# A change to a kernel

A Trainium2 kernel in raw Bass. Each change is traced through the code before it is run; then its result is given, and at the end why.

## The inputs

From the reference program:

~~~python
D_MODEL = 2048
BATCH = 1
SEQ = 256
DEPTH = 1
GRID_W = 64
CTX_LEN = 256
F_WIDTH = D_MODEL // 2
F_GROUPS = 4
F_GW = F_WIDTH // F_GROUPS
M_HEADS = 8
M_WIDTH = D_MODEL // 2
M_DV = M_WIDTH // M_HEADS
M_DK = M_DV // 2
QK_WIDTH = 2 * M_HEADS * M_DK
N_GATES = 4 * M_HEADS
PROJ_WIDTH = F_WIDTH + QK_WIDTH + M_WIDTH + M_WIDTH + N_GATES
MIX_WIDTH = F_WIDTH + M_WIDTH
CHUNK = 64
CONV_K = 3
N_KEYS = 128
N_EXPERTS = N_KEYS * N_KEYS
PEER_HEADS = 8
PEER_TOPK = 16
PEER_QDIM = 256
PEER_BLOCK = 128
N_MOD = 6
EPS = 1e-6
kernel_name = 'hybrid_fnet_mlstm_peer_dit'
_drawn_inputs = setup_inputs
def setup_inputs(seed: int = 0) -> dict:
    key = jax.random.key(seed)
    ks = jax.random.split(key, 20)
    nrm = lambda k, shape, s: jax.random.normal(k, shape, jnp.float32) * s
    L, D = DEPTH, D_MODEL
    f_bias = jnp.linspace(3.0, 6.0, M_HEADS, dtype=jnp.float32)
    i_bias = jnp.zeros((M_HEADS,), jnp.float32)
    gate_base = jnp.concatenate([i_bias, f_bias, i_bias, f_bias])
    return {
        'x': nrm(ks[0], (BATCH, SEQ, D), 1.0),
        'c': nrm(ks[1], (BATCH, D), 1.0),
        'ctx': nrm(ks[2], (BATCH, CTX_LEN, D), 1.0),
        'c_ctx': nrm(ks[3], (D,), 1.0),
        'w_mod': nrm(ks[4], (L, D, N_MOD * D), 0.5 * D ** -0.5),
        'b_mod': nrm(ks[5], (L, N_MOD * D), 0.02),
        'g_norm_mix': 1.0 + nrm(ks[6], (L, D), 0.02),
        'g_norm_ffn': 1.0 + nrm(ks[7], (L, D), 0.02),
        'w_in': nrm(ks[8], (L, D, PROJ_WIDTH), D ** -0.5),
        'b_gate': gate_base + nrm(ks[9], (L, N_GATES), 0.1),
        'conv_qk': nrm(ks[10], (L, CONV_K, CONV_K, QK_WIDTH), 1.0 / CONV_K),
        'g_fourier': 1.0 + nrm(ks[11], (L, F_WIDTH), 0.02),
        'g_mlstm': 1.0 + nrm(ks[12], (L, M_WIDTH), 0.02),
        'w_out': nrm(ks[13], (L, MIX_WIDTH, D), MIX_WIDTH ** -0.5),
        'w_query': nrm(ks[14], (L, D, PEER_HEADS * PEER_QDIM), D ** -0.5),
        'sub_keys': nrm(ks[15], (L, PEER_HEADS, 2, N_KEYS, PEER_QDIM // 2), (PEER_QDIM // 2) ** -0.5),
        'expert_u': nrm(ks[16], (L, N_EXPERTS, D), D ** -0.5),
        'expert_v': nrm(ks[17], (L, N_EXPERTS, D), 1.0),
        'g_final': 1.0 + nrm(ks[18], (D,), 0.02),
    }
def setup_inputs(seed=0):
    import zlib
    import numpy as np
    out = dict(_drawn_inputs(seed))
    spreads = {}
    factors = {'g_norm_mix': 3.939,
     'g_fourier': 46.945,
     'g_mlstm': 74.277,
     'g_final': 23.292,
     'g_norm_ffn': 12.7}
    for name, (base, spread) in spreads.items():
        noise = np.random.default_rng([zlib.crc32(name.encode()), seed]).standard_normal(out[name].shape)
        drawn = base * np.exp(spread * noise) if base else spread * noise
        out[name] = __import__('jax').numpy.asarray(drawn.astype(out[name].dtype))
    for name, factor in factors.items():
        out[name] = (out[name] * factor).astype(out[name].dtype)
    return out
~~~

## The kernel

This version passes the check below. Parts that the changes do not touch are left out, as marked.

~~~python
from contextlib import ExitStack
import numpy as np
import concourse.bass as bass
from concourse import mybir
from concourse.alu_op_type import AluOpType as ALU
F32 = mybir.dt.float32
U32 = mybir.dt.uint32
ACT = mybir.ActivationFunctionType
AX_X = mybir.AxisListType.X
P = 128
D = 2048
KB = D // P
T = 256
TB = T // P
GRID_W = 64
ROWS = T // GRID_W
CH = 512
KH = KB // 2
FW = D // 2
FG = 4
GW = FW // FG
MH = 8
DV = 128
DK = 64
EPS = 1e-6
PH = 8
NK = 128
TOPK = 16
FAR = -1e30
LOWEST = -3e38
FN_BANKS = ((0, 1), (5, 6))
REDUCE_BEHIND = [3, 5, 7, 11, 15, 17, 19, 21, 24, 26]
J0 = 4
PICK_STEPS = 24
C_ID = 0
C_DFT = C_ID + P
C_MASK = C_DFT + 2 * CH
C_IOTA = C_MASK + 2 * P
C_ONE = C_IOTA + 16
C_EPS = C_ONE + 32
C_ZERO = C_EPS + 1
C_ALL = C_ZERO + P + 15
V_C = 0
V_B = 32
V_G = 64
V_CONV = 80
V_ALL = V_CONV + 72
W_IN_CHUNKS = [3, 2, 4, 5, 0, 1, 6, 7]
GATE_ROWS = [0, 64, 32, 96]
NG = 104
MODB = 16
MODB_EARLY, MODB_LATE = 2, 12
def constants():
    c = np.zeros((P, C_ALL), np.float32)
    c[:, C_ID:C_ID + P] = np.eye(P)
    for b in range(2):
        a = 2 * np.pi * ((np.outer(b * P + np.arange(P), np.arange(T))) % T) / T
        c[:, C_DFT + b * CH:C_DFT + b * CH + T] = np.cos(a)
        c[:, C_DFT + b * CH + T:C_DFT + (b + 1) * CH] = np.sin(a)
    s, j = np.meshgrid(np.arange(P), np.arange(P), indexing="ij")
    c[:, C_MASK:C_MASK + P] = np.where(s <= j, 0.0, FAR)
    c[:, C_MASK + P:C_MASK + 2 * P] = np.where(s >= j, 0.0, FAR)
    c[:, C_IOTA:C_IOTA + 16] = np.arange(16)
    c[:, C_ONE:C_ONE + 32] = 1.0
    c[:, C_EPS] = EPS
    return c
def build(nc, x, c, ctx, c_ctx, w_mod, b_mod, g_norm_mix, g_norm_ffn, w_in, b_gate, conv_qk,
          g_fourier, g_mlstm, w_out, w_query, sub_keys, expert_u, expert_v, g_final, consts, out):
    with ExitStack() as stack:
        def sb(name, shape, dt=F32):
            return stack.enter_context(nc.sbuf_tensor(name, shape, dt))
        def sem(name):
            return stack.enter_context(nc.semaphore(name))
        ps = stack.enter_context(nc.psum_tensor("ps", [P, 8, CH], F32))
        ring = sb("ring", [P, 8, D])
        A = sb("A", [P, TB, D])
        B = sb("B", [P, TB, D])
        H = sb("H", [P, KB, CH])
        KT = sb("KT", [P, 4, 2 * T])
        QT = sb("QT", [P, 4, T])
        VX = sb("VX", [P, 4, MH, DV + 1])
        modrow = sb("modrow", [P, D])
        gy = sb("gy", [P, D])
        K = sb("K", [P, C_ALL])
        wg = sb("wg", [P, KB, NG])
        acc = sb("acc", [P, 2, CH])
        qh = sb("qh", [P, 2, 4, T])
        vec = sb("vec", [P, V_ALL])
        shT = sb("shT", [P, 2, KB])
        gT = sb("gT", [P, 2, KB])
        gsb = sb("gsb", [NG, 2 * T])
        t1 = sb("t1", [40, 2 * T])
        t2 = sb("t2", [40, 2 * T])
        negm = sb("negm", [40, T])
        bg = sb("bg", [NG, 1])
        uT = sb("uT", [P, 6, 40])
        st = sb("st", [P, 64])
        small = sb("small", [P, 16])
        ident = K[:, C_ID:C_ID + P]
        ones32 = K[:, C_ONE:C_ONE + 32]
        eps = K[:, C_EPS:C_EPS + 1]
        zeros = K[:, C_ZERO:C_ZERO + P]
        dft = K[:, C_DFT:C_DFT + 2 * CH].rearrange("p (b n) -> p b n", b=2)
        flat = lambda t: t[:].rearrange("p a b -> p (a b)")
        ringf, Hf, KTf, QTf = flat(ring), flat(H), flat(KT), flat(QT)
        VXf = VX[:].rearrange("p a b c -> p (a b c)")
        W = [ringf[:, i * KH * CH:(i + 1) * KH * CH].rearrange("p (k n) -> p k n", k=KH)
             for i in range(4)]
        rows = flat(acc)[0:32, 0:3 * P]
        moda = VXf[0:2, 0:2 * D]
        conv_rows = QTf[0:9, 0:2 * CH]
        kraw = B[:, 0, :].rearrange("p (j t) -> p j t", j=4)
        qraw = B[:, 1, 0:4 * T].rearrange("p (j t) -> p j t", j=4)
        wexp = B[:, 0, :].rearrange("p (d s j) -> p d s j", d=2, s=4)
        hm = B[:, 1, :].rearrange("p (b n) -> p b n", b=2)
        pts = Hf[:, 6144:8192].rearrange("p (r b n) -> p r b n", r=2, b=2)
        tmp = ringf[:, 0:4 * D]
        yT = Hf[:, 0:4096].rearrange("p (k t) -> p k t", k=KB)
        ga1, sh2 = Hf[:, 4096:6144], Hf[:, 6144:8192]
        ga2 = KTf[:, 0:D]
        g2 = VXf[:, 0:D]
        h2T = yT
        keys_raw = gy[:].rearrange("p (h n) -> p h n", h=2 * PH)
        keysT = modrow[:].rearrange("p (h n) -> p h n", h=2 * PH)
        sc = Hf[:, 4096:8192]
        xtmp = QTf[:, 0:2 * CH]
        stage = QTf[:, 0:2 * NK]
        cand, work = QTf[:, 256:512], QTf[:, 512:768]
        siu, pos, half = (QTf[:, a:z].bitcast(U32) for a, z in ((768, 800), (800, 816), (816, 832)))
        halff, sv, si = QTf[:, 832:848], QTf[:, 848:880], QTf[:, 880:912]
        top, sel, eflt = QTf[:, 912:928], QTf[:, 928:960], QTf[:, 960:976]
        topd, dots, wgt, act_t, soft = (VXf[:, D + 256 * i:D + 256 * (i + 1)] for i in range(5))
        sums = VXf[:, D + 1280:D + 1296]
        eidx = flat(acc)[:, 0:256].bitcast(U32)
        wgf = flat(wg)
        diag = wgf[:, 0:4 * P].rearrange("p (s n) -> p s n", s=4)
        slot_idx = wgf[:, 4 * P:4 * P + 8].bitcast(U32)
        names = """picked pick_step sums_inv ld_const ld_c ld_rows ld_x ld_ctx ld_wg ld_bg ld_gy ld_bm
        ld_x2 ld_gffn ld_keys ld_gfin wg_zero modrow_zero silu_c vec_psum vec_ready moda_free
        modcol_psum mod_ready ssq std rstd xn_ready xT_psum ht_act ht_dve w_free m_free modb_red
        modb_free proj_free gates_psum abs_ready ln_ready thr_in thr_ready u_ready uT_psum
        uT_ready kconv qconv k_ready q_ready ones_v fn1_done fn1_free fn2_done fn2_free s_done
        diag_in exp_done p_done num_done num_free y_ready yT_psum yT_ready bc_psum bc_free
        g2_ready o_sig hsq out_free x1_ready ssq2 std2 h2_ready h2T_psum h2T_ready keys_psum
        keys_ready q_free score_psum score_ready u_free pair_free dots_ready gelu_done wgt_ready
        diag_ready copied ssq3 std3 final_ready stored dve act""".split()
        S = {n: sem(n) for n in names}
        w_ld = [sem(f"w_ld{i}") for i in range(2)]
        m_ld = [sem(f"m_ld{i}") for i in range(2)]
        u_ld = [sem(f"u_ld{i}") for i in range(4)]
        v_ld = [sem(f"v_ld{i}") for i in range(4)]
        def chain(engine, name):
            count = [0]
            def link(ins):
                count[0] += 1
                ins.then_inc(S[name], 1)
                engine.wait_ge(S[name], count[0])
            return link
        def dve_chain(engine):
            def steps(n):
                count = [0]
                def step(ins):
                    count[0] += 1
                    assert count[0] <= PICK_STEPS
                    ins.then_inc(S["pick_step"], 1)
                    engine.wait_ge(S["pick_step"], n * PICK_STEPS + count[0])
                return step
            return steps
        block = stack.enter_context(nc.Block())
        @block.sync
        def _(sp):
            sp.dma_start(K[:], consts).then_inc(S["ld_const"], 16)
            def load(piece, src, kh, n0):
                sp.dma_start(W[piece % 2], src[kh * KH * P:(kh + 1) * KH * P, n0].rearrange(
                    "(k p) n -> p k n", p=P)).then_inc(w_ld[piece % 2], 16)
            wm, wi = w_mod[0], w_in[0]
            for kh in range(2):
                load(kh, wm, kh, bass.ds(0, CH))
            sp.dma_start(A[:], x[0].rearrange("(b p) d -> p b d", p=P)).then_inc(S["ld_x"], 16)
            sp.dma_start(B[:], ctx[0].rearrange("(b p) d -> p b d", p=P)).then_inc(S["ld_ctx"], 16)
            with sp.Fori(1, 8) as n:
                for kh in range(2):
                    sp.wait_ge(S["w_free"], n * 2 + (kh - 1))
                    load(kh, wm, kh, bass.ds(n * CH, CH))
            for i, n in enumerate(W_IN_CHUNKS):
                for kh in range(2):
                    sp.wait_ge(S["w_free"], 16 + 2 * i + kh - 1)
                    load(kh, wi, kh, bass.ds(n * CH, CH))
            sp.wait_ge(S["y_ready"], 1)
            for base, src in ((32, w_out[0]), (40, w_query[0])):
                with sp.Fori(0, 4) as n:
                    for kh in range(2):
                        sp.wait_ge(S["w_free"], n * 2 + (base + kh - 1))
                        load(kh, src, kh, bass.ds(n * CH, CH))
            for b in range(TB):
                sp.wait_ge(S["final_ready"], b + 1)
                sp.dma_start(out[0, b * P:(b + 1) * P, :], B[:, b, :]).then_inc(S["stored"], 16)
            sp.wait_ge(S["stored"], 16 * TB)
        @block.gpsimd
        def _(pool):
            nc.gpsimd.memset(wg[:], 0.0).then_inc(S["wg_zero"], 1)
            nc.gpsimd.memset(bg[:], 0.0).then_inc(S["wg_zero"], 1)
            nc.gpsimd.memset(modrow[:], 0.0).then_inc(S["modrow_zero"], 1)
            pool.wait_ge(S["wg_zero"], 2)
            gates0 = 8 * CH
            for g, r in enumerate(GATE_ROWS):
                pool.dma_start(wg[:, :, r:r + MH],
                               w_in[0][:, gates0 + g * MH:gates0 + (g + 1) * MH].rearrange(
                                   "(k p) n -> p k n", p=P)).then_inc(S["ld_wg"], 16)
                pool.dma_start(bg[r:r + MH, :], b_gate[0:1, g * MH:(g + 1) * MH].rearrange(
                    "a n -> n a")).then_inc(S["ld_bg"], 16)
            pool.wait_ge(S["modrow_zero"], 1)
            for r in range(4):
                pool.dma_start(modrow[32 * r:32 * r + 1, :], b_mod[0:1, (2 + r) * D:(3 + r) * D]
                               ).then_inc(S["ld_bm"], 16)
            pool.dma_start(gy[:, 0:FW], g_fourier.to_broadcast([P, FW])).then_inc(S["ld_gy"], 16)
            pool.dma_start(gy[:, FW:D], g_mlstm.to_broadcast([P, FW])).then_inc(S["ld_gy"], 16)
            pool.wait_ge(S["w_free"], 11)
            wm = w_mod[0]
            def load(m, kh):
                pool.dma_start(W[2 + kh], wm[kh * KH * P:(kh + 1) * KH * P,
                                             bass.ds(m * CH + 2 * D, CH)].rearrange(
                    "(k p) n -> p k n", p=P)).then_inc(m_ld[kh], 16)
            for kh in range(2):
                load(0, kh)
            def load_from(m0, m1):
                with pool.Fori(m0, m1) as m:
                    for kh in range(2):
                        pool.wait_ge(S["m_free"], m * 2 + (kh - 1))
                        load(m, kh)
            load_from(1, MODB_LATE + 1)
            pool.wait_ge(S["num_done"], 4 * MH)
            pool.dma_start(g2, g_norm_ffn.to_broadcast([P, D])).then_inc(S["ld_gffn"], 16)
            pool.wait_ge(S["y_ready"], 1)
            pool.dma_start(B[:], x[0].rearrange("(b p) d -> p b d", p=P)).then_inc(S["ld_x2"], 16)
            pool.dma_start(keys_raw, sub_keys[0].rearrange("h p n d -> n (h p) d")
                           ).then_inc(S["ld_keys"], 16)
            load_from(MODB_LATE + 1, MODB)
            pool.wait_ge(S["keys_psum"], 16)
            pool.dma_start(gy[:], g_final.rearrange("(a d) -> a d", a=1).to_broadcast([P, D])
                           ).then_inc(S["ld_gfin"], 16)
            def gather(table, slot, rank, index, count, loaded):
                nc.gpsimd.tensor_copy(index, eidx[:, bass.ds(rank, 1)]).then_inc(S["copied"], 1)
                pool.wait_ge(S["copied"], count)
                pool.nop(nofuse=True)
                nc.gpsimd.indirect_dma_start(
                    ring[:, slot, :], None, table, bass.IndirectOffsetOnAxis(ap=index, axis=0)
                ).then_inc(loaded, 16)
            def gather_u(rank, s, count):
                pool.wait_ge(S["u_free"], rank + 1)
                gather(expert_u[0], 4 + s, rank, slot_idx[:, s:s + 1], count, u_ld[s])
            def gather_v(rank, s, count):
                pool.wait_ge(S["pair_free"], rank + 1)
                gather(expert_v[0], s, rank, slot_idx[:, 4 + s:5 + s], count, v_ld[s])
            quads = TOPK // 4
            pool.wait_ge(S["picked"], 1)
            with pool.Fori(0, quads) as q:
                for s in range(4):
                    gather_u(q * 4 + s, s, q * 4 + (s + 1))
            pool.wait_ge(S["w_free"], 48)
            with pool.Fori(1, TB * PH) as g:
                pool.wait_ge(S["picked"], g + 1)
                pool.nop(nofuse=True)
                with pool.Fori(0, quads) as q:
                    for s in range(4):
                        done = g * 32 + q * 8 + (2 * s - 16)
                        gather_u(g * TOPK + q * 4 + s, s, done + 1)
                        gather_v(g * TOPK + q * 4 + (s - TOPK), s, done + 2)
            with pool.Fori(0, quads) as q:
                for s in range(4):
                    last = (TB * PH - 1) * TOPK
                    gather_v(q * 4 + (last + s), s, q * 4 + (2 * last + TOPK + s + 1))
        @block.scalar
        def _(act):
            link = chain(act, "act")
            nc_a = nc.scalar
            def fnet_out(g):
                act.wait_ge(S["fn2_done"], g + 1)
                for b in range(TB):
                    src = ps[:, (2, 7)[g % 2], b * T:(b + 1) * T]
                    nc_a.copy(A[:, b, g * GW:(g + 1) * GW], src)
                    nc_a.activation(tmp[:, (g * 2 + b) * GW:(g * 2 + b + 1) * GW], src, ACT.Square,
                                    accum_out=st[:, 8 + b * FG + g:9 + b * FG + g]
                                    ).then_inc(S["fn2_free"], 1)
            act.dma_start(rows[0:KB, 0:P], c[0].rearrange("(k p) -> k p", p=P)).then_inc(S["ld_c"], 16)
            act.dma_start(rows[KB:2 * KB, 0:P], c_ctx.rearrange("(k p) -> k p", p=P)
                          ).then_inc(S["ld_c"], 16)
            act.dma_start(rows[0:32, P:2 * P], b_mod[0, 0:2 * D].rearrange("(k p) -> k p", p=P)
                          ).then_inc(S["ld_rows"], 16)
            act.dma_start(rows[0:KB, 2 * P:3 * P], g_norm_mix[0].rearrange("(k p) -> k p", p=P)
                          ).then_inc(S["ld_rows"], 16)
            act.dma_start(conv_rows, conv_qk[0].rearrange("a b n -> (a b) n")
                          ).then_inc(S["ld_rows"], 16)
            act.wait_ge(S["ld_c"], 32)
            nc_a.activation(rows[:, 0:P], rows[:, 0:P], ACT.Silu).then_inc(S["silu_c"], 1)
            act.wait_ge(S["ld_const"], 16)
            for i, (tile, loaded) in enumerate(((B, "ld_ctx"), (A, "ld_x"))):
                act.wait_ge(S[loaded], 16)
                for b in range(TB):
                    o = (2 * i + b) * D
                    nc_a.activation(Hf[:, o:o + D], tile[:, b, :], ACT.Square,
                                    accum_out=st[:, 2 * i + b:2 * i + b + 1]).then_inc(S["ssq"], 1)
            act.wait_ge(S["ssq"], 4)
            nc_a.activation(st[:, 4:8], st[:, 0:4], ACT.Sqrt, bias=eps, scale=1.0 / D
                            ).then_inc(S["std"], 1)
            act.wait_ge(S["mod_ready"], 1)
            for k in range(0, KB, 2):
                act.wait_ge(S["xT_psum"], k + 1)
                for side, c_ in ((0, 1), (1, 0)):
                    cols = slice(side * T, (side + 1) * T)
                    ins = nc_a.activation(H[:, k, cols], ps[:, k % 6, cols], ACT.Identity,
                                          bias=shT[:, c_, k:k + 1], scale=gT[:, c_, k:k + 1])
                ins.then_inc(S["ht_act"], 1)
            act.wait_ge(S["ld_bg"], 64)
            act.wait_ge(S["gates_psum"], 1)
            nc_a.activation(gsb[:], ps[0:NG, 0, :], ACT.Identity, bias=bg[:]
                            ).then_inc(S["proj_free"], 1)
            group = 1
            for i, n in enumerate(W_IN_CHUNKS[:4]):
                act.wait_ge(S["w_free"], 16 + 2 * (i + 1))
                for j in range(4):
                    bank = ps[:, group % 7, :]
                    if n == 3:
                        dst, src = kraw[:, j, :], bank
                    elif n == 2:
                        dst, src = qraw[:, j, :], bank[:, 0:T]
                    else:
                        h0 = (n - 4) * 4
                        dst = VX[:, j, h0:h0 + 4, 0:DV]
                        src = bank.rearrange("p (h d) -> p h d", h=4)
                    nc_a.copy(dst, src).then_inc(S["proj_free"], 1)
                    group += 1
                if n == 2:
                    act.wait_ge(S["abs_ready"], 1)
                    link(nc_a.activation(t2[:], t2[:], ACT.Exp, scale=-1.0))
                    nc_a.activation(t2[:], t2[:], ACT.Ln, bias=K[0:40, C_ONE:C_ONE + 1]
                                    ).then_inc(S["ln_ready"], 1)
            for b in range(4):
                ins = nc_a.activation(VX[:, b, :, DV:DV + 1], K[:, C_ONE:C_ONE + MH].unsqueeze(2),
                                      ACT.Copy)
            ins.then_inc(S["ones_v"], 1)
            for j in range(4):
                act.wait_ge(S["kconv"], j + 1)
                nc_a.activation(KT[:, j, :], KT[:, j, :], ACT.Silu).then_inc(S["k_ready"], 1)
            for j in range(4):
                act.wait_ge(S["qconv"], j + 1)
                nc_a.activation(QT[:, j, :], QT[:, j, :], ACT.Silu).then_inc(S["q_ready"], 1)
            act.wait_ge(S["thr_in"], 1)
            nc_a.activation(t2[:, T:2 * T], t2[:, T:2 * T], ACT.Exp, scale=-1.0
                            ).then_inc(S["thr_ready"], 1)
            act.wait_ge(S["uT_ready"], 1)
            for h in range(MH):
                if h % 2 == 1:
                    i = 4 + h // 2
                    n = W_IN_CHUNKS[i]
                    act.wait_ge(S["w_free"], 16 + 2 * (i + 1))
                    col = n * CH if n < 2 else FW + (n - 6) * CH
                    for b in range(TB):
                        nc_a.copy(A[:, b, col:col + CH], ps[:, 5 + b, :]).then_inc(S["proj_free"], 1)
                act.wait_ge(S["diag_in"], 2 * (h + 1))
                for d in range(2):
                    r = 32 * d + h
                    w = wexp[:, d]
                    mb = ps[:, 2, d * T:(d + 1) * T]
                    for b in range(2):
                        nc_a.activation(w[:, b, :], mb, ACT.Exp, bias=uT[:, b, r:r + 1])
# ... lines 367 to 415 left out
            for n in range(4):
                act.wait_ge(S["w_free"], 40 + 2 * (n + 1))
                for i in range(2):
                    nc_a.copy(qh[:, n % 2, 2 * i:2 * i + 2, :],
                              ps[:, 2 * (n % 2) + i, :].rearrange("p (j t) -> p j t", j=2)
                              ).then_inc(S["q_free"], 1)
                for b in range(TB):
                    act.wait_ge(S["score_psum"], TB * n + b + 1)
                    o = b * 2 * PH * NK + n * CH
                    nc_a.copy(sc[:, o:o + CH], ps[:, 4 + 2 * (n % 2) + b, :]
                              ).then_inc(S["score_ready"], 1)
            with act.Fori(0, TB * PH) as g:
                act.wait_ge(S["dots_ready"], g + 1)
                nc_a.activation(soft[:, bass.ds(g * TOPK, TOPK)], topd[:, bass.ds(g * TOPK, TOPK)],
                                ACT.Exp, accum_out=sums[:, bass.ds(g, 1)])
                nc_a.activation(act_t[:, bass.ds(g * TOPK, TOPK)], dots[:, bass.ds(g * TOPK, TOPK)],
                                ACT.Gelu_apprx_tanh).then_inc(S["gelu_done"], 1)
                act.wait_ge(S["wgt_ready"], g + 1)
                for r in range(TOPK):
                    act.wait_ge(S["pair_free"], g * TOPK + (r + 1))
                    nc_a.activation(diag[:, r % 4, :], ident, ACT.Copy,
                                    scale=wgt[:, bass.ds(g * TOPK + r, 1)]
                                    ).then_inc(S["diag_ready"], 1)
            for b in range(TB):
# ... lines 440 to 444 left out
        def _(pe):
            mm, tr = nc.tensor.matmul, nc.tensor.transpose
            pe.wait_ge(S["ld_const"], 16)
            pe.wait_ge(S["silu_c"], 1)
            pe.wait_ge(S["ld_rows"], 48)
            tr(ps[:, 7, V_C:V_C + 32], rows[:, 0:P], ident[0:32, 0:32])
            tr(ps[:, 7, V_B:V_B + 32], rows[:, P:2 * P], ident[0:32, 0:32])
# ... lines 452 to 456 left out
            pe.wait_ge(S["vec_ready"], 1)
            with pe.Fori(0, 4) as n2:
                for par in range(2):
                    pe.wait_ge(S["moda_free"], n2 * 2 + (par + 1))
                    for kh in range(2):
                        pe.wait_ge(w_ld[kh], n2 * 32 + (16 * par + 16))
                        for k in range(KH):
                            kk = kh * KH + k
                            ins = mm(ps[0:2, par, :], vec[:, kk:32:KB], W[kh][:, k, :],
                                     start=kk == 0, stop=kk == KB - 1)
                        ins.then_inc(S["w_free"], 1)
            pe.wait_ge(S["moda_free"], 2 + 8)
            for j in range(2 * KB):
# ... lines 470 to 485 left out
            def reduce_modb(m):
                pe.wait_ge(S["m_free"], 2 * (m + 1))
                if m >= 1:
                    pe.wait_ge(S["modb_free"], m)
                r = 32 * (m // 4)
                mm(ps[r:r + 32, 7, :], ones32, acc[:, m % 2, :], start=True, stop=True
                   ).then_inc(S["modb_red"], 1)
            def project(i, kh, banks):
                n = W_IN_CHUNKS[i]
                pe.wait_ge(w_ld[kh], 16 * (8 + i + 1))
                for j, number in enumerate(banks):
# ... lines 497 to 510 left out
                    if j == len(banks) - 1:
                        ins.then_inc(S["w_free"], 1)
                    if (step := 8 * i + 4 * kh + j) in REDUCE_BEHIND and i < 4:
                        reduce_modb(MODB_EARLY + REDUCE_BEHIND.index(step))
# ... lines 515 to 570 left out
            def positions(g):
                if g >= 2:
                    pe.wait_ge(S["fn1_free"], 2 * (g - 1))
                for b in range(2):
                    for t in range(TB):
                        ins = mm(ps[:, FN_BANKS[g % 2][b], :],
                                 A[:, t, g * GW + b * P:g * GW + (b + 1) * P], dft[:, t, :],
                                 start=t == 0, stop=t == TB - 1)
                ins.then_inc(S["fn1_done"], 1)
            def channels(g):
                pe.wait_ge(S["fn1_free"], 2 * (g + 1))
                if g >= 2:
                    pe.wait_ge(S["fn2_free"], 2 * (g - 1))
                for t in range(TB):
                    for i in range(4):
                        part, b = i // 2, i % 2
                        ins = mm(ps[:, (2, 7)[g % 2], t * T:(t + 1) * T],
                                 pts[:, g % 2, b, part * T + t * P:part * T + (t + 1) * P],
                                 dft[:, b, part * T:(part + 1) * T], start=i == 0, stop=i == 3)
                ins.then_inc(S["fn2_done"], 1)
# ... lines 591 to 607 left out
            def spread(r, n):
                mm(ps[:, 4 + n, :], K[:, C_ID + r:C_ID + r + 1].to_broadcast([P, P]),
                   modrow[:, n * CH:(n + 1) * CH], start=True, stop=True
                   ).then_inc(S["bc_psum"], 1)
# ... lines 612 to 617 left out
            pe.wait_ge(S["yT_ready"], KB)
            with pe.Fori(0, 2) as n2:
                for par in range(2):
                    for b in range(TB):
                        pe.wait_ge(S["out_free"], n2 * 4 + (2 * par + b + 1))
                    for kh in range(2):
                        pe.wait_ge(w_ld[kh], n2 * 32 + 16 * (16 + par + 1))
                        for b in range(TB):
                            for k in range(KH):
                                kk = kh * KH + k
                                ins = mm(ps[:, 2 * par + b, :], yT[:, kk, b * P:(b + 1) * P],
                                         W[kh][:, k, :], start=kk == 0, stop=kk == KB - 1)
                        ins.then_inc(S["w_free"], 1)
                    pe.wait_ge(S["m_free"], n2 * 4 + 2 * (MODB_LATE + par + 1))
                    pe.wait_ge(S["modb_free"], n2 * 2 + (MODB_LATE + par))
# ... lines 633 to 637 left out
            for n in range(4):
                spread(96, n)
            for i in range(2 * PH):
                tr(ps[:, i // 4, (i % 4) * P:(i % 4 + 1) * P], keys_raw[:, i, :], ident
                   ).then_inc(S["keys_psum"], 1)
# ... lines 643 to 653 left out
            for n in range(4):
                if n >= 2:
                    pe.wait_ge(S["q_free"], 2 * (n - 1))
                for kh in range(2):
                    pe.wait_ge(w_ld[kh], 16 * (20 + n + 1))
                    for j in range(4):
                        for k in range(KH):
                            kk = kh * KH + k
                            ins = mm(ps[:, 2 * (n % 2) + j // 2, (j % 2) * T:(j % 2 + 1) * T],
                                     W[kh][:, k, j * P:(j + 1) * P], h2T[:, kk, :],
                                     start=kk == 0 and j % 2 == 0, stop=kk == KB - 1,
                                     skip_group_check=True)
                    ins.then_inc(S["w_free"], 1)
                pe.wait_ge(S["q_free"], 2 * (n + 1))
                for b in range(TB):
                    if n >= 2:
                        pe.wait_ge(S["score_ready"], TB * (n - 2) + b + 1)
                    for i in range(4):
                        ins = mm(ps[:, 4 + 2 * (n % 2) + b, i * P:(i + 1) * P],
                                 qh[:, n % 2, i, b * P:(b + 1) * P], keysT[:, 4 * n + i, :],
                                 start=True, stop=True)
                    ins.then_inc(S["score_psum"], 1)
            pe.wait_ge(S["score_ready"], 8)
            for b in range(TB):
                for n in range(4):
                    ins = mm(ps[:, 4 * b + n, :], zeros, K[:, 0:CH], start=True, stop=True)
                if b == 0:
                    ins.then_inc(S["pair_free"], 4)
                quads = PH * TOPK // 4
                with pe.Fori(b * quads, (b + 1) * quads) as q:
                    for s in range(4):
                        pe.wait_ge(S["diag_ready"], q * 4 + (s + 1))
# ... lines 686 to 692 left out
        def _(dve):
# ... lines 694 to 722 left out
            for n in range(8):
                dve.wait_ge(S["w_free"], 2 * n + 2)
                v.tensor_copy(moda[:, n * CH:(n + 1) * CH], ps[0:2, n % 2, :]
                              ).then_inc(S["moda_free"], 1)
# ... lines 727 to 747 left out
            def modb_out(m):
                dve.wait_ge(S["modb_red"], m + 1)
                r = 32 * (m // 4)
                row = modrow[r:r + 1, (m % 4) * CH:(m % 4 + 1) * CH]
                v.tensor_tensor(row, ps[r:r + 1, 7, :], row, ALU.add).then_inc(S["modb_free"], 1)
            def conv_k(j):
                taps = vec[:, V_CONV + 9 * (4 + j):V_CONV + 9 * (5 + j)]
                link(v.tensor_scalar(KT[:, j, 0:T], kraw[:, j, 0:T], taps[:, 4:5], None, ALU.mult))
                link(v.scalar_tensor_tensor(out=KT[:, j, 1:T], in0=kraw[:, j, 0:T - 1],
                                            scalar=taps[:, 3:4], in1=KT[:, j, 1:T],
                                            op0=ALU.mult, op1=ALU.add))
                link(v.scalar_tensor_tensor(out=KT[:, j, 0:T - 1], in0=kraw[:, j, 1:T],
                                            scalar=taps[:, 5:6], in1=KT[:, j, 0:T - 1],
                                            op0=ALU.mult, op1=ALU.add))
                conv_grid(KT[:, j, T:2 * T], kraw[:, j, T:2 * T], taps, "kconv")
            def conv_grid(dst, src, taps, done):
                link(v.tensor_scalar(dst, src, taps[:, 4:5], None, ALU.mult))
                d = dst.rearrange("p (r w) -> p r w", r=ROWS)
                s = src.rearrange("p (r w) -> p r w", r=ROWS)
                around = [i for i in range(9) if i != 4]
                for i in around:
# ... lines 769 to 775 left out
                    if i == around[-1]:
                        ins.then_inc(S[done], 1)
                    else:
                        link(ins)
            def gates():
                fg = t1
                dve.wait_ge(S["proj_free"], 1)
                link(v.tensor_copy(fg[:], gsb[64:104, :]))
                link(v.scalar_tensor_tensor(out=t2[:], in0=fg[:], scalar=-1.0, in1=fg[:],
                                            op0=ALU.mult, op1=ALU.max))
                v.tensor_scalar(t1[:], fg[:], 0.0, None, ALU.min).then_inc(S["abs_ready"], 1)
# ... lines 787 to 832 left out
            def diagonals(h):
                dve.wait_ge(S["s_done"], h + 1)
                for d in range(2):
                    for b in range(2):
                        w = wexp[:, d, 2 + b, b * P:(b + 1) * P]
                        ins = v.scalar_tensor_tensor(
                            out=w, in0=ps[:, 2, d * T + b * P:d * T + (b + 1) * P],
                            scalar=uT[:, 2 + b, 32 * d + h:32 * d + h + 1],
                            in1=K[:, C_MASK + d * P:C_MASK + (d + 1) * P], op0=ALU.add, op1=ALU.add)
                    ins.then_inc(S["diag_in"], 1)
# ... lines 843 to 856 left out
            def flat2(ap):
                return ap.rearrange("p s j -> p (s j)")
# ... lines 859 to 893 left out
            dve.wait_ge(S["o_sig"], 1)
            dve.wait_ge(S["ld_gy"], 32)
            for b in range(TB):
                for g in range(FG):
                    a = A[:, b, g * GW:(g + 1) * GW]
                    v.scalar_tensor_tensor(out=a, in0=a, scalar=st[:, 32 + b * FG + g:33 + b * FG + g],
                                           in1=gy[:, g * GW:(g + 1) * GW], op0=ALU.mult, op1=ALU.mult)
                link(v.tensor_tensor(A[:, b, FW:D], A[:, b, FW:D], gy[:, FW:D], ALU.mult))
                for h in range(MH):
                    a = A[:, b, FW + h * DV:FW + (h + 1) * DV]
                    ins = v.scalar_tensor_tensor(out=a, in0=hm[:, b, h * DV:(h + 1) * DV],
                                                 scalar=st[:, 40 + b * MH + h:41 + b * MH + h], in1=a,
                                                 op0=ALU.mult, op1=ALU.mult)
            ins.then_inc(S["y_ready"], 1)
            v.memset(small[:, 1:2], 0.0).then_inc(S["out_free"], 4)
            dve.wait_ge(S["ld_gffn"], 16)
            for n in range(4):
                dve.wait_ge(S["bc_psum"], 8 + n + 1)
                o = g2[:, n * CH:(n + 1) * CH]
                v.scalar_tensor_tensor(out=o, in0=ps[:, 4 + n, :], scalar=1.0, in1=o, op0=ALU.add,
                                       op1=ALU.mult).then_inc(S["g2_ready"], 1)
            dve.wait_ge(S["ld_x2"], 16)
            dve.wait_ge(S["bc_free"], 8)
            dve.wait_ge(S["g2_ready"], 4)
            for n in range(4):
                modb(MODB_LATE + n)
                if n >= 1:
                    modb_out(MODB_LATE + n - 1)
                dve.wait_ge(S["w_free"], 32 + 2 * n + 2)
                for b in range(TB):
                    o = B[:, b, n * CH:(n + 1) * CH]
                    t = xtmp[:, b * CH:(b + 1) * CH]
                    v.tensor_tensor(t, ps[:, 2 * (n % 2) + b, :], ga1[:, n * CH:(n + 1) * CH],
                                    ALU.mult).then_inc(S["out_free"], 1)
                    dve.wait_ge(S["out_free"], 4 + 2 * n + b + 1)
                    v.tensor_tensor(o, o, t, ALU.add).then_inc(S["x1_ready"], 1)
            modb_out(MODB - 1)
            dve.wait_ge(S["std2"], 1)
            link(v.reciprocal(st[:, 4:6], st[:, 2:4]))
            for b in range(TB):
                link(v.scalar_tensor_tensor(out=A[:, b, :], in0=B[:, b, :], scalar=st[:, 4 + b:5 + b],
                                            in1=g2, op0=ALU.mult, op1=ALU.mult))
                v.tensor_tensor(A[:, b, :], A[:, b, :], sh2, ALU.add).then_inc(S["h2_ready"], 1)
            v.memset(small[:, 3:4], 0.0).then_inc(S["u_free"], 4)
            iota = K[:, C_IOTA:C_IOTA + TOPK]
            steps = dve_chain(dve)
            def pick(g, n):
                step = steps(n)
                def top16(values, indices, src, scratch):
                    dve.nop(nofuse=True)
                    step(v.max(values[:, 0:8], src))
                    dve.nop(nofuse=True)
                    v.max_index(indices[:, 0:8], values[:, 0:8], src)
                    step(v.match_replace(scratch, values[:, 0:8], src, LOWEST))
                    dve.nop(nofuse=True)
                    step(v.max(values[:, 8:16], scratch))
                    dve.nop(nofuse=True)
                    return v.max_index(indices[:, 8:16], values[:, 8:16], scratch)
                grid = [P, TOPK, TOPK]
                sq = lambda t: t.rearrange("p (a c) -> p a c", a=TOPK)
                step(v.tensor_copy(stage, sc[:, bass.ds(g * (2 * NK), 2 * NK)]))
                for p_ in range(2):
                    ins = top16(sv[:, 16 * p_:16 * p_ + 16], siu[:, 16 * p_:16 * p_ + 16],
                                stage[:, p_ * NK:(p_ + 1) * NK], work[:, p_ * NK:(p_ + 1) * NK])
                step(ins)
                v.tensor_copy(si, siu)
                step(v.tensor_tensor(sq(cand), sv[:, 0:16].unsqueeze(2).to_broadcast(grid),
                                     sv[:, 16:32].unsqueeze(1).to_broadcast(grid), ALU.add))
                step(top16(top, pos, cand, work))
                for p_ in range(2):
                    op, k = (ALU.logical_shift_right, 4) if p_ == 0 else (ALU.bitwise_and, 15)
                    step(v.tensor_scalar(half, pos, k, None, op))
                    step(v.tensor_copy(halff, half))
                    step(v.tensor_tensor(sq(work), halff.unsqueeze(2).to_broadcast(grid),
                                         iota.unsqueeze(1).to_broadcast(grid), ALU.is_equal))
                    step(v.tensor_tensor(sq(work), sq(work), si[:, 16 * p_:16 * p_ + 16].unsqueeze(1)
                                         .to_broadcast(grid), ALU.mult))
                    step(v.reduce_sum(sel[:, p_ * 16:(p_ + 1) * 16], sq(work), AX_X))
                step(v.scalar_tensor_tensor(out=eflt, in0=sel[:, 0:16], scalar=float(NK),
                                            in1=sel[:, 16:32], op0=ALU.mult, op1=ALU.add))
                v.tensor_tensor(topd[:, bass.ds(g * TOPK, TOPK)], top,
                                top[:, 0:1].to_broadcast([P, TOPK]), ALU.subtract)
                v.tensor_copy(eidx[:, bass.ds(g * TOPK, TOPK)], eflt).then_inc(S["picked"], 1)
                dve.wait_ge(S["picked"], n + 1)
            def dot(g, b):
                for r in range(TOPK):
                    s = r % 4
                    dve.wait_ge(u_ld[s], g * 64 + 16 * (r // 4 + 1))
                    v.scalar_tensor_tensor(
                        out=ring[:, 4 + s, :], in0=ring[:, 4 + s, :], scalar=1.0, in1=A[:, b, :],
                        op0=ALU.mult, op1=ALU.mult,
                        accum_out=dots[:, bass.ds(g * TOPK + r, 1)]).then_inc(S["u_free"], 1)
                dve.wait_ge(S["u_free"], g * TOPK + (TOPK + 4))
                v.memset(small[:, 2:3], 0.0).then_inc(S["dots_ready"], 1)
                dve.wait_ge(S["gelu_done"], g + 1)
                v.reciprocal(small[:, 1:2], sums[:, bass.ds(g, 1)]).then_inc(S["sums_inv"], 1)
                dve.wait_ge(S["sums_inv"], g + 1)
                v.scalar_tensor_tensor(
                    out=wgt[:, bass.ds(g * TOPK, TOPK)], in0=act_t[:, bass.ds(g * TOPK, TOPK)],
                    scalar=small[:, 1:2], in1=soft[:, bass.ds(g * TOPK, TOPK)],
                    op0=ALU.mult, op1=ALU.mult).then_inc(S["wgt_ready"], 1)
            dve.wait_ge(S["score_ready"], 1)
            pick(0, 0)
            pick(1, 1)
            for b, g0, g1 in ((0, 0, PH), (1, PH, 2 * PH - 2)):
                with dve.Fori(g0, g1) as g:
                    dot(g, b)
                    dve.wait_ge(S["score_ready"], 8)
                    pick(g + 2, g + 2)
            with dve.Fori(2 * PH - 2, 2 * PH) as g:
                dot(g, 1)
            dve.wait_ge(S["ld_gfin"], 16)
            for b in range(TB):
                dve.wait_ge(S["pair_free"], 4 + P * (b + 1))
                for n in range(4):
                    t = ring[:, 4 + b, n * CH:(n + 1) * CH]
                    ins = v.tensor_tensor(t, ps[:, 4 * b + n, :], ga2[:, n * CH:(n + 1) * CH], ALU.mult)
                link(ins)
                v.tensor_tensor(B[:, b, :], B[:, b, :], ring[:, 4 + b, :], ALU.add
                                ).then_inc(S["ssq3"], 1)
                dve.wait_ge(S["std3"], b + 1)
                link(v.reciprocal(st[:, 4 + b:5 + b], st[:, 2 + b:3 + b]))
                v.scalar_tensor_tensor(out=B[:, b, :], in0=B[:, b, :], scalar=st[:, 4 + b:5 + b],
                                       in1=gy[:], op0=ALU.mult, op1=ALU.mult
                                       ).then_inc(S["final_ready"], 1)
INPUTS = ["x", "c", "ctx", "c_ctx", "w_mod", "b_mod", "g_norm_mix", "g_norm_ffn", "w_in", "b_gate",
          "conv_qk", "g_fourier", "g_mlstm", "w_out", "w_query", "sub_keys", "expert_u", "expert_v",
          "g_final"]
def kernel(**inputs):
    from concourse import bacc
    from concourse.bass_utils import run_bass_kernel_spmd
    nc = bacc.Bacc("TRN2", target_bir_lowering=False, num_devices=1)
    arrays = {f"in_{n}": np.ascontiguousarray(inputs[n]) for n in INPUTS}
    arrays["in_consts"] = constants()
    args = [nc.dram_tensor(n, a.shape, mybir.dt.from_np(a.dtype), kind="ExternalInput").ap()
            for n, a in arrays.items()]
    out = nc.dram_tensor("out_x", (1, T, D), F32, kind="ExternalOutput").ap()
    build(nc, *args, out)
    result = run_bass_kernel_spmd(nc, [arrays], core_ids=[0])
    return result.results[0]["out_x"]
~~~

## The check

Each version is built for the chip and then run in the instruction-level simulator with its race detector on. The run must end, and the outputs must be finite and agree with the reference within bounds. A version can fail by a data race, a semaphore race, a deadlock, NaN or inf, wrong values, a read of memory that it has not written, or a refusal by the build. The simulator fills memory that was never written with NaN and refuses most reads of bytes that still belong to an earlier tile.

## Change 1, to the kernel above

~~~diff
--- before.py
+++ after.py
@@ -31,6 +31,7 @@
 FN_BANKS = ((0, 1), (5, 6))
 REDUCE_BEHIND = [3, 5, 7, 11, 15, 17, 19, 21, 24, 26]
 J0 = 4
+LAG = 2
 PICK_STEPS = 24
 C_ID = 0
 C_DFT = C_ID + P
@@ -174,14 +175,19 @@
                 sp.dma_start(W[piece % 2], src[kh * KH * P:(kh + 1) * KH * P, n0].rearrange(
                     "(k p) n -> p k n", p=P)).then_inc(w_ld[piece % 2], 16)
             wm, wi = w_mod[0], w_in[0]
+            sp.wait_ge(S["ld_c"], 32)
+            sp.wait_ge(S["ld_rows"], 48)
             for kh in range(2):
                 load(kh, wm, kh, bass.ds(0, CH))
+            def load_moda(n0, n1):
+                with sp.Fori(n0, n1) as n:
+                    for kh in range(2):
+                        sp.wait_ge(S["w_free"], n * 2 + (kh - 1))
+                        load(kh, wm, kh, bass.ds(n * CH, CH))
+            load_moda(1, 3)
             sp.dma_start(A[:], x[0].rearrange("(b p) d -> p b d", p=P)).then_inc(S["ld_x"], 16)
             sp.dma_start(B[:], ctx[0].rearrange("(b p) d -> p b d", p=P)).then_inc(S["ld_ctx"], 16)
-            with sp.Fori(1, 8) as n:
-                for kh in range(2):
-                    sp.wait_ge(S["w_free"], n * 2 + (kh - 1))
-                    load(kh, wm, kh, bass.ds(n * CH, CH))
+            load_moda(3, 8)
             for i, n in enumerate(W_IN_CHUNKS):
                 for kh in range(2):
                     sp.wait_ge(S["w_free"], 16 + 2 * i + kh - 1)
@@ -202,6 +208,7 @@
             nc.gpsimd.memset(bg[:], 0.0).then_inc(S["wg_zero"], 1)
             nc.gpsimd.memset(modrow[:], 0.0).then_inc(S["modrow_zero"], 1)
             pool.wait_ge(S["wg_zero"], 2)
+            pool.wait_ge(S["w_free"], 2)
             gates0 = 8 * CH
             for g, r in enumerate(GATE_ROWS):
                 pool.dma_start(wg[:, :, r:r + MH],
@@ -253,23 +260,24 @@
                 pool.wait_ge(S["pair_free"], rank + 1)
                 gather(expert_v[0], s, rank, slot_idx[:, 4 + s:5 + s], count, v_ld[s])
             quads = TOPK // 4
-            pool.wait_ge(S["picked"], 1)
-            with pool.Fori(0, quads) as q:
-                for s in range(4):
-                    gather_u(q * 4 + s, s, q * 4 + (s + 1))
+            for g in range(LAG):
+                pool.wait_ge(S["picked"], g + 1)
+                with pool.Fori(0, quads) as q:
+                    for s in range(4):
+                        gather_u(q * 4 + (g * TOPK + s), s, q * 4 + (g * TOPK + s + 1))
             pool.wait_ge(S["w_free"], 48)
-            with pool.Fori(1, TB * PH) as g:
+            with pool.Fori(LAG, TB * PH) as g:
                 pool.wait_ge(S["picked"], g + 1)
                 pool.nop(nofuse=True)
                 with pool.Fori(0, quads) as q:
                     for s in range(4):
-                        done = g * 32 + q * 8 + (2 * s - 16)
+                        done = g * (2 * TOPK) + q * 8 + (2 * s - LAG * TOPK)
                         gather_u(g * TOPK + q * 4 + s, s, done + 1)
-                        gather_v(g * TOPK + q * 4 + (s - TOPK), s, done + 2)
-            with pool.Fori(0, quads) as q:
+                        gather_v(g * TOPK + q * 4 + (s - LAG * TOPK), s, done + 2)
+            left = (TB * PH - LAG) * TOPK
+            with pool.Fori(0, LAG * quads) as q:
                 for s in range(4):
-                    last = (TB * PH - 1) * TOPK
-                    gather_v(q * 4 + (last + s), s, q * 4 + (2 * last + TOPK + s + 1))
+                    gather_v(q * 4 + (left + s), s, q * 4 + (TB * PH * TOPK + left + s + 1))
         @block.scalar
         def _(act):
             link = chain(act, "act")
~~~

### Trace

1. Hunks in order.
 - Hunk 1 adds the constant `LAG = 2`.
 - Hunk 2 (sync) adds waits on `ld_c` >= 32 and `ld_rows` >= 48 before the first weight loads. It splits the `w_mod` loop into `load_moda(1, 3)` and `load_moda(3, 8)`, with the A and B loads between them. It touches W[0], W[1], A, B, `w_ld`, `w_free`, `ld_x`, `ld_ctx`.
 - Hunk 3 (Pool) adds `pool.wait_ge(S["w_free"], 2)` before the gate-weight loads into `wg` and `bg`.
 - Hunk 4 (Pool) gathers `expert_u` rows for groups 0 and 1 up front. It then runs groups 2..15 with `gather_v` two groups behind `gather_u`, and ends with a tail of 2*quads trips. It touches ring slots 0..7, `slot_idx`, `copied`, `u_free`, `pair_free`, `u_ld`, `v_ld`, `picked`.

2. Sync waits: can `ld_c` and `ld_rows` be reached with nothing from sync? The ACT queue issues the `rows` and `conv_rows` loads (two on `ld_c` = 32, three on `ld_rows` = 48) before its first wait. Both totals are full, so each wait means all of those DMAs have landed. No dependence on sync; closed.

3. `load_moda(1, 3)`: n=1 waits `w_free` >= 1 and 2; n=2 waits 3 and 4. PE produces two per chunk. The PE waits for chunks 0 and 1 are `moda_free` >= 1 and >= 2, and `pe.wait_ge(S["moda_free"], 2 + 8)` after eight DVE copies puts the starting credit at 2. So `w_free` = 4 needs W loads already issued plus `vec_ready`. The lines that produce `vec_ready` are left out; nothing printed ties it to A or B. `load_moda(3, 8)` continues with n=3: 5 and 6, up to n=7: 13 and 14. The next wait is 16+0+0-1 = 15, as before. The sequence of pieces on W[0] and W[1] is unchanged, so `w_ld` counts hold.

4. ACT meets `ld_ctx` later than before, but before that it has already issued Silu with `silu_c`, which PE needs. So PE does not wait on A or B for the first two chunks, and this order makes no printed cycle.

5. Pool's `w_free` >= 2 is met once PE finishes chunk 0. PE needs `ld_const`, `silu_c`, `ld_rows`, `vec_ready`, `moda_free` and `w_ld`; none of the printed ones comes from Pool's later loads. `modrow_zero` and `wg_zero` were incremented before the new wait. The consumers of `ld_wg`, `ld_bg` and `ld_bm` merely start later. `w_free` only rises, and only PE's in-order matmuls raise it, so a >= 2 wait has one meaning.

6. Hunk 4, `copied` counts. Group 0 uses 1..16 and group 1 uses 17..32. In the loop at g=2, q=0, s=0, `done` = 2*32 + 0 + (0 - 32) = 32, so the waits are 33 and 34. At g=15, q=3, s=3, `done` = 480 + 24 + (6 - 32) = 478, with waits 479 and 480. The tail has `left` = 14*16 = 224 and a first count of 256+224+1 = 481; its last trip (q=7, s=3) is 28+480+3+1 = 512. The ranks of v run 0..223 in the loop and 224..255 in the tail. The counts are exact.

7. Memory reuse for the early u gathers. Slots 4..7 are refilled only after `u_free` >= rank+1, and rank 16 wants 17, meaning dot(0) r=12 has finished with slot 4. `picked` >= 2 guards `eidx` for group 1. v gathers into slots 0..3 stay behind `w_free` >= 48. No conflict appears here.

8. Progress: is there enough credit for Pool to run two groups ahead when it interleaves one u with one v on one queue? The credit rules are these:
 - `gather_u(rank)` needs `u_free` >= rank+1. `u_free` starts at 4 and each dot rank adds 1.
 - `dot(g)` ends with `dve.wait_ge(S["gelu_done"], g + 1)`, so ranks of dot(g+1) come only after ACT's Gelu for g.
 - ACT, for each g, runs exp and Gelu, waits for `wgt_ready`, then issues sixteen diagonals, each after `pair_free` >= g*16+r+1, before it reaches g+1.
 - `pair_free` starts at 4. The PE lines that consume the v rows are partly left out, but the final DVE wait `4 + P * (b + 1)` gives one increment per rank, and `diag_ready` paces PE rank by rank.

9. First trips. Pool gathers u ranks 0..3 on the initial credit. dot(0) frees as it goes, reaching `u_free` = 20, and ranks up to 19 follow. ACT does Gelu for group 0 with no v needed, `gelu_done` = 1, and DVE finishes dot(0) and pick(2). ACT then issues diagonals r=0..3 on `pair_free` = 4 and stops at r=4, which needs 5. dot(1) runs; ranks 20..31 are gathered as `u_free` rises, and it ends at `u_free` = 36. It sets `dots_ready` = 2 and waits for `gelu_done` >= 2.

10. Pool at g=2 (`picked` is 3). `gather_u(32)` needs 33: met. `gather_v(0)` needs `pair_free` 1: met. The pairs (33, 1), (34, 2), (35, 3) need u credits 34, 35, 36: met. Next is `gather_u(36)`, q=1, s=0, which needs `u_free` >= 37. Only dot(2) r=0 gives that. `gather_v(4)` stands behind it on the same in-order Pool stream.

11. ACT meanwhile. v ranks 0..3 let PE raise `pair_free` to at most 8. ACT issues diagonals r=4..7 and then waits at r=8 for `pair_free` >= 9. That needs v rank 4, which Pool has not issued. So ACT never leaves group 0, Gelu for group 1 is never run and `gelu_done` stays at 1.

12. The cycle: DVE in dot(1) waits for `gelu_done` 2, ACT waits for `pair_free` 9, PE lacks v rank 4, and Pool waits for `u_free` 37, which DVE gives only in dot(2). Does another source feed `u_free`? The printed ones are the memset `then_inc(S["u_free"], 4)` and the dot instructions. Could hidden PE lines raise `pair_free` without v rank 4? PE also needs `diag_ready`, and ACT has issued only eight diagonals, so not past 12 even with no v wait; and rank 4's row would not be loaded.

13. Check of the former lag on the same arithmetic: at g=1, ranks 16..31 need `u_free` up to 32, and dot(1), which needs only `gelu_done` >= 1 to begin, supplies up to 36, so all sixteen v rows are issued and ACT leaves group 0. The credit fits at a lag of one and not at two, because the last twelve u ranks of group 2 depend on dot(2).

14. Weighing. The reordered loads and the new early waits close as far as printed. The stop in steps 10 to 12 follows from counters alone, so it holds on every schedule; no race or wrong operand was found before it. The forecast is that the run stalls in the expert gather with four engines waiting on one another.

Verdict before the run: it deadlocks (chance of passing: 3 in 100).

### Result

The version deadlocked.

~~~text
DeadlockException: Deadlock detected!
simulate(): machine quiescent with 21 timeline(s) still parked — deadlock:
  Core 0: DVE waits for ACT, ACT waits for PE, PE waits for PL, PL waits for DVE.
  The program has branches, so an instruction said to be still to come may never run.
  Core 0: DVE is stuck at I-5103 (FusedRegOps, just before kernel.py:997): gelu_done (Sem182) is 1 and must be >= 2. ACT I-1035 (Activation, kernel.py:439) adds 1 on each pass of its loop, and ACT is stuck in that loop at I-5069.
  Core 0: ACT is stuck at I-5069 (FusedRegOps, just before kernel.py:444): pair_free (Sem180) is 8 and must be >= 9. PE I-2708 (Matmult, kernel.py:696) adds 1 on each pass of its loop, and PE is stuck in that loop at I-2705; 7 more instructions would add to it.
  Core 0: PE is stuck at I-2705 (Matmult, kernel.py:696): v_ld0 (Sem200) is 16 and must be >= 32. PL I-459 (DMACopy, kernel.py:253) adds 16 on each pass of its loop, and PL is stuck in that loop at I-5043; 1 more instruction would add to it.
  Core 0: PL is stuck at I-5043 (FusedRegOps, just before kernel.py:250): u_free (Sem179) is 36 and must be >= 37. DVE I-4163 (TensorScalarPtr, ke
~~~

## Trying a fix

Steps 10 to 12 found it: `gelu_done` 1 of 2, `pair_free` 8 of 9, `v_ld0` 16 of 32, `u_free` 36 of 37, where the message is cut. Group g-2's v gathers must precede group g's credit-blocked u gathers; issuing them first keeps `LAG = 2` and its `copied` total.

~~~diff
--- before.py
+++ after.py
@@ -272,7 +272,10 @@
                 with pool.Fori(0, quads) as q:
                     for s in range(4):
-                        done = g * (2 * TOPK) + q * 8 + (2 * s - LAG * TOPK)
-                        gather_u(g * TOPK + q * 4 + s, s, done + 1)
-                        gather_v(g * TOPK + q * 4 + (s - LAG * TOPK), s, done + 2)
+                        done = g * (2 * TOPK) + q * 4 + (s - LAG * TOPK)
+                        gather_v(g * TOPK + q * 4 + (s - LAG * TOPK), s, done + 1)
+                with pool.Fori(0, quads) as q:
+                    for s in range(4):
+                        done = g * (2 * TOPK) + q * 4 + (s - LAG * TOPK)
+                        gather_u(g * TOPK + q * 4 + s, s, done + (TOPK + 1))
             left = (TB * PH - LAG) * TOPK
             with pool.Fori(0, LAG * quads) as q:
~~~

With all sixteen v rows of group g-2 issued first, ACT can leave that group and raise `gelu_done` to g; DVE then enters `dot(g)` and supplies the later u credits. At g=2 `copied` runs 33 to 48 for v and 49 to 64 for u; g=15 ends at 480, before the tail's 481. Each index column stays guarded by `pair_free` or `u_free`. The left-out PE lines and a fault hidden behind the stall remain the risk, a small one. Chance of passing: 92 in 100.

The patched version passed the check.

The run confirms that the stall is gone and the outputs agree; the patched version was not run on a chip. It cures the fault and keeps both groups gathered up front. It gives up the u and v pairing inside a group. "Group g-2's v gathers must precede" is too wide: its first twelve suffice, and u ranks 16g to 16g+3, already in credit, could still go ahead of them.

## Why change 1 failed

The deciding rule comes from the code's counters: on one in-order queue, a gather that waits for credit must not stand ahead of a gather on which the return of that credit depends. Before the change, v trailed u by one group, so the credit that `dot(g)` returned covered every u row paired with the v rows of group g-1.

A chip would hang too (not run): the Trainium skill's hang page lists an unsatisfiable set of semaphore waits as a cause.

The trace in hindsight. The verdict and its counts held, but one aside in step 12 is false: with no v wait, `pair_free` would not stop at 12, because each rise would let ACT issue another diagonal and PE add again. Only the v row holds it at 8. Steps 10 to 12 decided it, and step 13's contrast also holds. Steps 8 and 12 leaned on partly left-out PE lines for one `pair_free` per v row; the message settles it with the Matmult that adds 1 on each pass and the `v_ld0` wait. Step 3 left `vec_ready` open; the failing run got past it, and the patched version ran to its end with the reordered loads and early waits in place.

To carry over. When a prefetch is moved further ahead on a queue that also issues another stream, count the credit of the leading stream against the engine that returns it. Check whether that engine first waits on something the lagging stream must deliver.
